# A change to a kernel

A Trainium2 kernel in raw Bass. Each change is traced through the code before it is run; then its result is given, and at the end why.

## The inputs

From the reference program:

~~~python
D_MODEL = 1024
BATCH = 1
SEQ = 256
DEPTH = 2
HEAD_DIM = 64
ROT_DIM = HEAD_DIM // 4
ROPE_THETA = 500000.0
EPS = 1e-6
Q_BLOCK = 128
A_HEADS = 4
IDX_HEADS = 8
IDX_DIM = 64
INDEX_TOPK = 256
B_HEADS = 4
MOBA_BLOCK = 256
MOBA_TOPK = 3
MOBA_Q_CHUNK = 16
C_HEADS = 4
C_VDIM = 2 * HEAD_DIM
D_FF = 2816
WIDTH_A = A_HEADS * HEAD_DIM
WIDTH_B = B_HEADS * HEAD_DIM
WIDTH_C = C_HEADS * C_VDIM
MIX_WIDTH = WIDTH_A + WIDTH_B + WIDTH_C
IN_SPLITS = (A_HEADS * HEAD_DIM, HEAD_DIM, HEAD_DIM, IDX_HEADS * IDX_DIM, IDX_DIM, IDX_HEADS,
             B_HEADS * HEAD_DIM, B_HEADS * HEAD_DIM, B_HEADS * HEAD_DIM,
             C_HEADS * 2 * HEAD_DIM, C_HEADS * 2 * HEAD_DIM, C_HEADS * C_VDIM,
             D_MODEL, D_MODEL, D_MODEL)
IN_WIDTH = sum(IN_SPLITS)
SSD_EXPAND = 2
SSD_D_INNER = SSD_EXPAND * D_MODEL
SSD_HEAD_DIM = 64
SSD_HEADS = SSD_D_INNER // SSD_HEAD_DIM
SSD_GROUPS = 4
SSD_HPG = SSD_HEADS // SSD_GROUPS
SSD_STATE = 128
SSD_CONV = 4
SSD_CHUNK = 128
def setup_inputs(seed=0):
    out = dict(first_inputs(seed))
    for name, value in second_inputs(seed + 1).items():
        if name != "x":
            out[name + "_2"] = value
    return out
def setup_inputs(seed=0):
    import zlib
    import numpy as np
    out = dict(_drawn_inputs(seed))
    spreads = {}
    factors = {'diff_subln_g': 3.215,
     'ln_ffn1_2': 5.673,
     'ln_mix_2': 3.231,
     'conv_b_2': 4.037,
     'ssd_norm_2': 19.364,
     'q_lora_norm_2': 8.0,
     'kv_lora_norm_2': 8.0,
     'q_norm_2': 8.0,
     'k_norm_2': 8.0,
     'ln_ffn2_2': 6.806,
     'd_skip_2': 8.0}
    for name, (base, spread) in spreads.items():
        noise = np.random.default_rng([zlib.crc32(name.encode()), seed]).standard_normal(out[name].shape)
        drawn = base * np.exp(spread * noise) if base else spread * noise
        out[name] = __import__('jax').numpy.asarray(drawn.astype(out[name].dtype))
    for name, factor in factors.items():
        out[name] = (out[name] * factor).astype(out[name].dtype)
    return out
~~~

## The kernel

This version passes the check below. Parts that the changes do not touch are left out, as marked.

~~~python
import math
import numpy as np
import concourse.bass as bass
from concourse import mybir
from contextlib import ExitStack
F32 = mybir.dt.float32
I32 = mybir.dt.int32
ALU = mybir.AluOpType
ACT = mybir.ActivationFunctionType
AX = mybir.AxisListType
P = 128
SEQ, D, DEPTH, FF = 256, 1024, 2, 2816
TT = SEQ // P
KD = D // P
# ... lines 15 to 19 left out
R32 = mybir.dt.float32r
HD = 64
I_H, C_H, CV, TOPK = 8, 4, 128, SEQ // 4
# ... lines 23 to 35 left out
KI2 = INNER // P
# ... lines 37 to 51 left out
def build_program(nc, t, out):
    ctx = ExitStack()
    with ctx:
        def sb(name, shape, dt=F32):
            return ctx.enter_context(nc.sbuf_tensor(name, shape, dt))
# ... lines 57 to 80 left out
        psum = ctx.enter_context(nc.psum_tensor("banks", [P, 8, 512], F32))
# ... lines 82 to 86 left out
        def place(name, at, *shape, dt=F32):
            assert at + int(np.prod(shape)) <= ARENA, (name, at)
            return nc.alloc_sbuf_tensor_at(name, [P, *shape], dt, offset=arena_at + 4 * at)
        landed = [sem(f"landed{i}") for i in range(RAW)]
        hi_made = sem("hi_made")
        lo_made = {"V": sem("lo_by_vector"), "G": sem("lo_by_gpsimd")}
        chunk_read = sem("chunk_read")
        filled = [sem(f"filled{i}") for i in range(8)]
        bank_read = [sem(f"bank_read{i}") for i in range(8)]
# ... lines 96 to 124 left out
        turned_high = sem("turned_high")
        act_vec = sem("act_vec")
        vec_act = sem("vec_act")
        KINDS = (0, 0, 1, 1)
# ... lines 129 to 144 left out
        class Banks:
# ... lines 146 to 155 left out
            def key(self, name):
                if name[0] == "<":
                    return self.layer - 1, name[1:]
                if name[0] == ">":
                    return self.layer + 1, name[1:]
                return self.layer, name
            def of(self, s, n):
                return s, n + sum(PER_LAYER[s][kind] for kind in KINDS[:self.layer])
            def begin(self, pe, name, pool="g", bank=None):
                if bank is None:
                    bank = self.next[pool] + (0 if pool == "g" else 4)
                    self.next[pool] = (self.next[pool] + 1) % 4
                if self.n[bank]:
                    pe.wait_ge(bank_read[bank], self.n[bank])
                self.n[bank] += 1
                assert self.key(name) not in self.at, name
                self.at[self.key(name)] = bank, self.n[bank], len(self.through)
                return psum[:, bank, :], filled[bank]
            def was_read(self, eng, name):
                eng.wait_ge(bank_read[self.at[self.key(name)][0]], self.at[self.key(name)][1])
            def was_filled(self, eng, name):
                eng.wait_ge(filled[self.at[self.key(name)][0]], self.at[self.key(name)][1])
# ... lines 178 to 188 left out
        def stream(sp, banks, chunks, extras, c0, c1):
            for c in range(c0, c1):
                for to, small, done in extras.get(c, ()):
                    sp.dma_start(to, small).then_inc(done, 16)
                src, kc, n = chunks[c]
                if c >= RAW:
                    sp.wait_ge(*banks.lo[c - RAW])
# ... lines 196 to 199 left out
        def second_parts(eng, banks, chunks, c):
            _, kc, n = chunks[c]
            eng.wait_ge(hi_made, c + 1)
            eng.tensor_tensor(w_lo[:, c % SPLIT, 0:kc * n], raw[:, c % RAW, 0:kc * n],
                              w_hi[:, c % SPLIT, 0:kc * n].bitcast(F32), ALU.subtract).then_inc(banks.lo[c][0], 1)
        def gpsimd_parts(pool, banks, chunks, c0, c1):
            for c in range(c0, c1):
                if banks.makers[c] == "G":
                    second_parts(pool, banks, chunks, c)
        class Split:
# ... lines 210 to 212 left out
            def upto(self, last):
                while self.c <= min(last, len(self.chunks) - 1):
                    c = self.c
                    _, kc, n = self.chunks[c]
                    if self.first:
                        self.eng.wait_ge(landed[c % RAW], self.banks.landed_at[c])
                        if c >= SPLIT:
                            self.eng.wait_ge(*self.banks.through[c - SPLIT])
                        self.eng.activation(w_hi[:, c % SPLIT, 0:kc * n], raw[:, c % RAW, 0:kc * n],
                                            ACT.Copy).then_inc(hi_made, 1)
                    elif self.banks.makers[c] == "V":
                        second_parts(self.eng, self.banks, self.chunks, c)
                    self.c += 1
            def read(self, name):
                bank, n, c = self.banks.at[self.banks.key(name)]
                self.upto(c + self.ahead)
                self.eng.wait_ge(filled[bank], n)
                return psum[:, bank, :], (bank_read[bank], n)
            def before(self, name):
                self.upto(self.banks.at[self.banks.key(name)][2] + self.ahead)
            def was_filled(self, name):
                self.before(name)
                self.banks.was_filled(self.eng, name)
            def was_read(self, name):
                self.before(name)
                self.banks.was_read(self.eng, name)
        def take(pe, banks, chunks):
            c = banks.chunks
            banks.chunks += 1
            _, kc, n = chunks[c]
            pe.wait_ge(*banks.lo[c])
# ... lines 244 to 250 left out
        def chunk_done(banks, mm, name):
            if name:
                bank, n, c = banks.at[banks.key(name)]
                mm.then_inc(filled[bank], 1)
# ... lines 255 to 260 left out
        def product(pe, banks, chunks, name, lhs, kt, ready=None, halves=False, between=None):
            k0 = 0
            while k0 < kt:
# ... lines 264 to 266 left out
                for i in range(TT):
# ... lines 268 to 273 left out
                    if i < TT - 1 and k0 + kc == kt:
                        bank = banks.at[banks.key(f"{name}.{i}")]
                        banks.at[banks.key(f"{name}.{i}")] = bank[0], bank[1], len(banks.through)
                        mm.then_inc(filled[bank[0]], 1)
# ... lines 278 to 284 left out
        def finish(steps):
            for _ in steps:
                pass
        def deep(pe, banks, chunks, name, lhs, kt, bank0=0, ready=None, between=None, mid=None, flip=0):
            bank = lambda half, i: bank0 + 2 * (half ^ flip) + i
            def part(chunk, k0, half):
# ... lines 291 to 294 left out
                for i in range(TT):
# ... lines 296 to 302 left out
                    if k0 + 2 == kt and (half, i) != (1, TT - 1):
                        at = banks.at[banks.key(f"{name}.{i}{half}")]
                        banks.at[banks.key(f"{name}.{i}{half}")] = at[0], at[1], len(banks.through)
                        mm.then_inc(filled[at[0]], 1)
# ... lines 307 to 323 left out
        def turn(pe, banks, name, tiles, pool="a", bank=None):
            ps, done = banks.begin(pe, name, pool, bank)
            for a, tile in enumerate(tiles):
                for i in range(TT):
                    n = tile(i).shape[1]
                    mm = pe.transpose(ps[0:n, a * SEQ + i * P:a * SEQ + (i + 1) * P], tile(i), ident)
            mm.then_inc(done, 1)
        def split_turned(sp_, v, name, hi, lo, k):
# ... lines 332 to 335 left out
            dve.tensor_tensor(o(lo), ps, o(hi).bitcast(F32), ALU.subtract).then_inc(read[0], 1)
        def norm_pe(pe, banks, n, update=None, js=range(4), ahead="", bank0=None):
            for j in js:
                if update and j % 2 == 0:
                    for i in range(TT):
                        banks.was_read(pe, f"{update}.{i}{j // 2}")
                turn(pe, banks, f"{ahead}hT{n}.{j}",
                     [lambda i, k=k: x[:, i, k * P:(k + 1) * P] for k in (2 * j, 2 * j + 1)],
                     bank=None if bank0 is None else bank0 + j)
        def high_turned(spa, name, hi, k, gain=None, first=False):
            if not first:
                spa.before(name)
            spa.banks.was_filled(spa.eng, name)
            ps = psum[:, spa.banks.at[spa.banks.key(name)][0], :]
            if gain is None:
                ins = spa.eng.activation(hi[:, k:k + 2, :].rearrange("p a b -> p (a b)"), ps, ACT.Copy)
            else:
                for a in range(2):
                    ins = spa.eng.activation(hi[:, k + a, :], ps[:, a * SEQ:(a + 1) * SEQ], ACT.Copy, scale=gain(k + a))
            ins.then_inc(turned_high, 1)
            spa.banks.highs += 1
            spa.banks.high_at[spa.banks.key(name)] = spa.banks.highs
        def low_turned(spv, name, hi, lo, k, gain=None):
            ps, read = spv.read(name)
            spv.eng.wait_ge(turned_high, spv.banks.high_at[spv.banks.key(name)])
            if gain is None:
                o = lambda d: d[:, k:k + 2, :].rearrange("p a b -> p (a b)")
                ins = spv.eng.tensor_tensor(o(lo), ps, o(hi).bitcast(F32), ALU.subtract)
            else:
                for a in range(2):
                    ins = spv.eng.scalar_tensor_tensor(lo[:, k + a, :], ps[:, a * SEQ:(a + 1) * SEQ], gain(k + a),
                                                       hi[:, k + a, :].bitcast(F32), ALU.mult, ALU.subtract)
            ins.then_inc(read[0], 1)
        def norm_act(spa, banks, n, gain, update=None, more=0):
# ... lines 370 to 383 left out
        def rsqrt_parts(v, ss, scale, out_, work):
# ... lines 385 to 389 left out
            for _ in range(3):
# ... lines 391 to 394 left out
        def rsqrt(v, ss, scale, out_, work):
            finish(rsqrt_parts(v, ss, scale, out_, work))
        rstd = stat[:, 2:4]
        def norm_dve(spv, v, banks, n, gain, update=None, factor=1.0, more=0):
# ... lines 399 to 404 stand in the diff
            rsqrt(v, stat[:, 0:2], 1.0 / D, rstd, (stat[:, 4:6], stat[:, 6:8]))
# ... lines 406 to 412 stand in the diff
            def ready(k):
                if k % 2 == 0:
                    banks.was_read(pe, f"hT{n}.{k // 2}")
            return ready
        FG = [(FF // 512 * 512, FF % 512)] + [(c0, 512) for c0 in range(0, FF - 511, 512)]
        act_hi = place("act_hi", 0, KF, SEQ, dt=R32)
        act_lo = place("act_lo", KF * SEQ, KF, SEQ, dt=R32)
        sg = place("sg", 2 * KF * SEQ, 2, TT, 512)
        act_tok = place("act_tok", 2 * KF * SEQ + 2048, 2, TT, 512)
        def ffn_chunks(gate, up, down, l, first):
            (g, gc), (u, uc) = gate, up
# ... lines 424 to 430 left out
        def ffn_pe(pe, banks, chunks, f, n, update=None, after=None, extra=None, hbank=None):
            h = (h_hi, h_lo)
            start_bank = 2 if f == 0 else 0
            banks.next["g"] = start_bank
            def up_name(j):
                return f"up{f}.{j}" if j else f"both{f}"
            def turn_acts(j):
                c0, width = FG[j]
                for q in range(width // 256):
                    if q == 0:
                        for i in range(TT):
                            banks.was_read(pe, f"{up_name(j)}.{i}")
# ... lines 443 to 448 stand in the diff
                    continue
# ... lines 450 to 457 stand in the diff
                elif k % 2 == 0:
                    banks.was_read(pe, f"actT{f}.0.0")
            down = deep(pe, banks, chunks, f"down{f}", (act_hi, act_lo), KF, ready=ready, between=after,
                        flip=0 if start_bank else 1)
            next(down)
            turn_acts(len(FG) - 1)
            finish(down)
        def ffn_act(spa, banks, f, n):
            act = spa.eng
            spa.before(f"hT{n}.3")
            act.wait_ge(*banks.of(rstd_made, n + 1))
            width = FG[0][1]
            for i in range(TT):
                ps, _ = spa.read(f"both{f}.{i}")
# ... lines 472 to 480 left out
        def ffn_dve(spv, v, banks, f, extra=None):
# ... lines 482 to 485 left out
            for j, (c0, width) in enumerate(FG):
                for i in range(TT):
                    if j:
                        ps, read = spv.read(f"up{f}.{j}.{i}")
                        spv.was_read(f"gate{f}.{j}.{i}")
# ... lines 491 to 495 left out
                    if j >= 2 and i == 0:
# ... lines 497 to 506 stand in the diff
        probs = place("probs", 20368, 2, 2, SEQ)
# ... lines 508 to 515 left out
        def scores_pe(pe, banks, s, step):
            for u, pairs in enumerate(step.maps):
                ps, done = banks.begin(pe, f"sc{s}.{u}", bank=4 + u)
# ... lines 519 to 521 left out
                mm.then_inc(done, 1)
        def turn_pe(pe, banks, s, step):
            if step.combined:
                pe.wait_ge(*banks.of(mixed_made, s + 1))
            else:
                pe.wait_ge(*banks.of(probs_made, s + 1))
            ps, done = banks.begin(pe, f"tp{s}", bank=6)
            for u in range(len(step.values)):
                for j in range(step.i + 1):
                    mm = pe.transpose(ps[:, u * SEQ + j * P:u * SEQ + (j + 1) * P],
                                      bufs.p[:, s % 2, u, j * P:(j + 1) * P], ident)
            mm.then_inc(done, 1)
        def values_pe(pe, banks, s, step):
            banks.was_read(pe, f"tp{s}")
            ps, done = banks.begin(pe, f"pv{s}", bank=7)
            for u, value in enumerate(step.values):
                for j in range(step.i + 1):
                    rhs = value(j)
                    n = rhs.shape[1]
                    mm = pe.matmul(ps[:, u * n:(u + 1) * n], bufs.pT[:, s % 2, u, j * P:(j + 1) * P], rhs,
                                   start=j == 0, stop=j == step.i)
            mm.then_inc(done, 1)
# ... lines 544 to 603 left out
        def copied(eng, to, ps, i, read):
            return eng.activation(to, ps, ACT.Copy, scale=rstd[:, i:i + 1]).then_inc(read[0], 1)
# ... lines 606 to 625 left out
        GATE_AT = (2, 3, 0, 1, 4, 5)
        Q_SCALE = {QA: (160, 5), QB: (170, 8), QC: (186, 8), KC: (202, 8)}
# ... lines 628 to 646 left out
        def q_scale(c0, i, h):
            at, nh = Q_SCALE[c0]
# ... lines 649 to 677 left out
        STEPS1 = 16
        def mix1_pe(pe, banks, chunks):
            h = (h_hi, h_lo)
            banks.next["g"] = 0
            gate_steps = [product(pe, banks, chunks, f"gg{j}", h, KD, halves=j >= 2) for j in range(6)]
            def main(j):
                finish(product(pe, banks, chunks, f"pj{j}", h, KD, h_ready(pe, banks, 1) if j == 0 else None,
                               between=(lambda: norm_pe(pe, banks, 1, "down0", (2, 3))) if j == 0 else None))
            def turn_qk(j, n, pool="a"):
                pe.wait_ge(*banks.of(laid, n))
                turn(pe, banks, f"tr{j}", QK[2 * j:2 * j + 2], pool)
            for j in range(3):
                main(j)
            for j in range(4):
                turn_qk(j, 1)
            main(3)
# ... lines 694 to 705 stand in the diff
            finish(gate_steps[0])
            finish(gate_steps[1])
            for j in (4, 5):
                banks.was_read(pe, f"tr{j}")
            steps = steps1()
            for s in range(STEPS1):
                if s in (4, 8):
                    for j in ((6, 8), (7, 9))[s == 8]:
                        banks.was_read(pe, f"tr{j}")
# ... lines 715 to 736 stand in the diff
            turn_o(3, 6)
            def ready(first):
                def wait(k):
                    if k % 2 == 0:
                        banks.was_read(pe, f"oT{(first + k) // 2}")
                return wait
            def turn_last():
                for s in range(STEPS1 - 4, STEPS1):
                    banks.was_read(pe, f"pv{s}")
                turn_o(0, 4)
            def turn_m(j, bank):
                pe.wait_ge(*banks.of(merged_half, j // 2 + 1))
                turn(pe, banks, f"mT{j}", [lambda i, k=k: merged_c[:, i, k * P:(k + 1) * P] for k in (2 * j, 2 * j + 1)],
                     bank=bank)
# ... lines 751 to 753 left out
            def ready_m(k):
                if k == 2:
                    turn_m(2, 0)
                    turn_m(3, 1)
# ... lines 758 to 764 stand in the diff
                        between=lambda: norm_pe(pe, banks, 2, "wo", (0, 1), bank0=4)))
        def mix1_act(spa, banks):
            act = spa.eng
            def main(j):
                c0, n = MG[j]
                for i in range(TT):
                    ps, read = spa.read(f"pj{j}.{i}")
                    copied(act, proj[:, i, c0:c0 + n], ps[:, 0:n], i, read)
# ... lines 773 to 776 left out
            def gate(j):
                at = 512 * GATE_AT[j]
                for i in range(TT):
                    ps, read = spa.read(f"gg{j}.{i}")
                    if j < 2:
                        act.activation(gates1[:, i, at:at + 512], ps, ACT.Sigmoid, scale=rstd[:, i:i + 1]).then_inc(read[0], 1)
                    else:
                        copied(act, gates1[:, i, at:at + 512], ps, i, read)
# ... lines 785 to 791 left out
            def value_squares(s, step):
                at = (s - 4) % 2 * C_H + (s - 4) // 2
                banks.was_read(act, f"pv{s}")
                act.activation(junk[:, at * CV:at * CV + CV], step.to[0], ACT.Square,
                               accum_out=c_squares[:, at:at + 1]).then_inc(squared, 1)
# ... lines 797 to 807 left out
            for i in range(TT):
# ... lines 809 to 815 left out
                main(4 + i)
                square(2 + i, 4 + i, (QC, KC)[i], 8)
            main(6)
            turned((4, 5))
            gate(0)
            gate(1)
            steps = steps1()
            for s in range(STEPS1 + 1):
                if s < STEPS1:
# ... lines 825 to 834 stand in the diff
                        value_squares(s - 2, steps[s - 2])
            high_turned(spa, "oT1", o_hi, 2)
            subg = lambda k: SUBG
            high_turned(spa, "oT2", o_hi, 4, subg)
            high_turned(spa, "oT3", o_hi, 6, subg)
            values_act(spa, banks, STEPS1 - 1, steps[STEPS1 - 1])
            high_turned(spa, "oT0", o_hi, 0)
# ... lines 842 to 850 left out
        def mix1_dve(spv, v, banks, m0):
            dve = spv.eng
            def lo(c):
                spv.upto(m0 + c)
# ... lines 855 to 898 left out
            for m, c0 in enumerate((KA, KI)):
                key = proj[:, :, c0:c0 + HD].unsqueeze(2).broadcast_to([P, TT, 2, HD])
# ... lines 901 to 947 left out
            steps = steps1()
# ... lines 949 to 1027 left out
        y_hi = place("y_hi", 0, KI2, SEQ, dt=R32)
        y_lo = place("y_lo", 10432, KI2, SEQ, dt=R32)
# ... lines 1030 to 1034 left out
        ys = place("ys", 22208, TT, D)
# ... lines 1036 to 1039 left out
        kT2 = place("kT2", 4096, 12, SEQ)
        probs2 = place("probs2", 0, 2, 2, SEQ)
# ... lines 1042 to 1050 stand in the diff
        DTB, ALOG, DSK = vecs[:, 384:416], vecs[:, 416:448], vecs[:, 448:480]
        both32 = lambda a: ssd_v[:, a:a + 64].rearrange("p (i h) -> p i h", i=TT)
# ... lines 1053 to 1066 left out
        STEPS2 = 8
# ... lines 1068 to 1111 left out
        def mix2_pe(pe, banks, chunks):
            h = (h_hi, h_lo)
            banks.next["g"] = 0
            ready = h_ready(pe, banks, 1)
# ... lines 1116 to 1124 left out
            def turn_x(g):
                pe.wait_ge(*banks.of(convolved, g + 3))
                for j in range(TT):
                    ps, done = banks.begin(pe, f"xs{g}{j}", "a")
                    for k in range(4):
                        mm = pe.transpose(ps[:, k * P:(k + 1) * P], xbcT[:, 4 * g + k, j * P:(j + 1) * P], ident)
                    mm.then_inc(done, 1)
            for p in range(6):
# ... lines 1133 to 1135 left out
                if p == 2:
                    pe.wait_ge(*banks.of(laid, 1))
                    ps, done = banks.begin(pe, "acum", "a")
                    for j in range(TT):
                        pe.matmul(ps[:, 32 * j:32 * j + 32], tri, dta[:, j, :], start=True, stop=True)
                    pe.matmul(ps[:, 64:96], ones[:, :], dta[:, 0, :], start=True, stop=True).then_inc(done, 1)
                if p == 4:
                    pe.wait_ge(*banks.of(convolved, 2))
                    for j in range(TT):
                        ps, done = banks.begin(pe, f"cb{j}", "a")
# ... lines 1146 to 1149 left out
                        mm.then_inc(done, 1)
                    ps, done = banks.begin(pe, "Bt", "a")
                    for g in range(GROUPS):
                        mm = pe.transpose(ps[:, g * P:(g + 1) * P], xbcT[:, 16 + g, 0:P], ident)
                    mm.then_inc(done, 1)
# ... lines 1155 to 1159 left out
            def state_of(g):
# ... lines 1161 to 1163 left out
                ps, done = banks.begin(pe, f"st{g}", "a")
                pe.matmul(ps, B_tok[:, g * P:(g + 1) * P], x_state[:, g % 2, :], start=True, stop=True).then_inc(done, 1)
            def off_of(g):
                banks.was_read(pe, f"st{g}")
                ps, done = banks.begin(pe, f"of{g}", "a")
                pe.matmul(ps, xbcT[:, 20 + g, P:SEQ], state[:, g % 2, :], start=True, stop=True).then_inc(done, 1)
# ... lines 1170 to 1188 left out
            for s in range(n + 2):
                if s < n:
                    g, j, hh = SCAN[s]
                    ps, done = banks.begin(pe, f"R{s}", bank=4 + s % 2)
# ... lines 1193 to 1196 left out
                    mm.then_inc(done, 1)
# ... lines 1198 to 1202 left out
                if s >= 2:
                    g, j, hh = SCAN[s - 2]
                    pe.wait_ge(*banks.of(maps_made, s - 1))
                    ps, done = banks.begin(pe, f"dg{s - 2}", bank=6 + s % 2)
# ... lines 1207 to 1210 left out
                    mm.then_inc(done, 1)
            def turn_y(qs):
                for q in qs:
                    pe.wait_ge(*banks.of(gated, q // 2 + 1))
                    turn(pe, banks, f"yT{q}", [lambda i, k=k: y[:, i, k * P:(k + 1) * P] for k in (2 * q, 2 * q + 1)])
            c = (c_hi, c_lo)
            for j in range(3):
                finish(product(pe, banks, chunks, f"uq{j}", c, 4))
                turn_y(range(2 * j, 2 * j + 2))
            turn_y((6, 7))
            for j in range(4):
# ... lines 1222 to 1228 stand in the diff
            for m, (buf, pes) in enumerate(((q2, q_pe), (kv2, k_pe))):
                step = QKW if m == 0 else 2 * P
                for p in range(4):
                    turn(pe, banks, f"qk{m}{p}", [lambda i, k=k: buf[:, i, k * step:k * step + P] for k in (2 * p, 2 * p + 1)])
                for p in range(2):
                    turn(pe, banks, f"qk{m}{4 + p}", [lambda i, k=k: pes[:, i, k * P:(k + 1) * P] for k in (2 * p, 2 * p + 1)])
            finish(so)
# ... lines 1236 to 1241 stand in the diff
                if s < STEPS2:
# ... lines 1243 to 1260 stand in the diff
                    turn_o(2)
                    turn_o(3)
                if k % 2 == 0:
                    banks.was_read(pe, f"oT{k // 2}")
            def turn_m(j):
                pe.wait_ge(*banks.of(merged_half, j // 2 + 1))
                turn(pe, banks, f"mT{j}", [lambda i, k=k: ys[:, i, k * P:(k + 1) * P] for k in (2 * j, 2 * j + 1)], bank=4 + j)
# ... lines 1268 to 1270 left out
            finish(deep(pe, banks, chunks, "ym", (o2_hi, o2_lo), KD, ready=ready_o, between=first_half))
            def ready_m(k):
                if k == 2:
                    turn_m(2)
                    turn_m(3)
                if k % 2 == 0:
# ... lines 1277 to 1283 stand in the diff
                act.wait_ge(*banks.of(conv_sums, j + 1))
                to = xbcT[:, 4 * XB[j]:4 * XB[j] + 4, :].rearrange("p a b -> p (a b)")
# ... lines 1286 to 1288 left out
            def narrow(i, name, c0, n):
                ps, read = spa.read(f"{name}.{i}")
                copied(act, tail[:, i, c0:c0 + n], ps[:, 0:n], i, read)
            narrow(0, "m0", 0, 512)
# ... lines 1293 to 1360 left out
            for j in range(3):
# ... lines 1362 to 1367 left out
                for q in (2 * j, 2 * j + 1):
                    high_turned(spa, f"yT{q}", y_hi, 2 * q, ssd_g)
            for q in (6, 7):
                high_turned(spa, f"yT{q}", y_hi, 2 * q, ssd_g)
# ... lines 1372 to 1376 left out
            for i in range(TT):
# ... lines 1378 to 1383 stand in the diff
            keys = lambda i: kv2[:, i, :].rearrange("p (h d) -> p h d", d=2 * P)[:, :, 0:NOPE]
# ... lines 1385 to 1387 left out
            for j in range(2):
                for i in range(TT):
                    ps, read = spa.read(f"gm{j}.{i}")
                    act.activation(ys[:, i, 512 * j:512 * j + 512], ps, ACT.Sigmoid, scale=rstd[:, i:i + 1]).then_inc(read[0], 1)
            for m, to in enumerate((qT2, kT2)):
                for p in range(6):
                    ps, read = spa.read(f"qk{m}{p}")
# ... lines 1395 to 1414 stand in the diff
            for i in range(TT):
                for j in (2, 3):
                    banks.was_read(act, f"gm{j}.{i}")
            for i in range(TT):
                act.activation(gates2[:, i, :], gates2[:, i, :], ACT.Sigmoid).then_inc(gates_done, 1)
            for j in range(4):
                high_turned(spa, f"mT{j}", m2_hi, 2 * j)
# ... lines 1422 to 1427 left out
        def mix2_dve(spv, v, banks, m0):
            dve = spv.eng
            def lo(c):
                spv.upto(m0 + c)
# ... lines 1432 to 1570 left out
            for j in range(3):
                ps, read = spv.read(f"uq{j}.1")
                v.link_read(dve.tensor_scalar(q2[:, 1, 512 * j:512 * j + 512], ps, rstd_q[:, 1:2], None, ALU.mult), read)
                lo((26, 27, 29)[j])
                for q in range(2 * j, 2 * j + 2):
                    low_turned(spv, f"yT{q}", y_hi, y_lo, 2 * q, ssd_g)
            for q in (6, 7):
                low_turned(spv, f"yT{q}", y_hi, y_lo, 2 * q, ssd_g)
            lo(32)
            dve.wait_ge(*banks.of(squares, 12))
            v.link(dve.tensor_reduce(stat[:, 142:144], stat[:, 144:152].rearrange("p (i a) -> p i a", i=TT), AX.X, ALU.add))
            rsqrt(v, stat[:, 142:144], 1.0 / INNER, rstd_y, (stat[:, 4:6], stat[:, 6:8]))
# ... lines 1583 to 1591 stand in the diff
            lo(35)
            rt = [tmp2[:, 512 * m:512 * m + 512].rearrange("p (i h d) -> p i h d", i=TT, d=32) for m in range(4)]
# ... lines 1594 to 1624 left out
            steps = steps2()
            for s in range(STEPS2 + 1):
                if s < STEPS2:
                    scores_dve(spv, v, banks, s, steps[s])
                if s >= 1:
                    mixed_dve(spv, v, s - 1, steps[s - 1])
            for j in range(4):
                low_turned(spv, f"oT{j}", o2_hi, o2_lo, 2 * j)
            for half in range(2):
                for i in range(TT):
                    ps, read = spv.read(f"ym.{i}{half}")
                    dve.wait_ge(*banks.of(gates_done, i + 1))
                    part = slice(512 * half, 512 * half + 512)
# ... lines 1638 to 1645 stand in the diff
        ang, turns, sn = ang[:, :], turns[:, :], sn[:, :]
        def rope_angles(dve, v):
            v.link(dve.memset(ones[:, :], 1.0))
            dve.wait_ge(io, 16 * 3)
            v.link(dve.memset(late_mask[:, 0:P], 0.0))
            v.link(dve.tensor_copy(late_mask[:, P:SEQ], cmask))
            v.link(dve.tensor_copy(posf[:, :, :], pos[:, :, :]))
            for i in range(TT):
                for m, (a0, n) in enumerate(((0, 8), (8, 32))):
                    v.link(dve.tensor_scalar(ang[:, i * 40 + a0:i * 40 + a0 + n],
                                             const[:, C_FREQ + a0:C_FREQ + a0 + n],
                                             posf[:, m, i:i + 1], None, ALU.mult))
            v.link(dve.tensor_scalar(turns, ang, 1.0 / (2 * math.pi), 12582912.0, ALU.mult, ALU.add))
            v.link(dve.tensor_scalar(turns, turns, 12582912.0, None, ALU.subtract))
            c1 = 6.28125
            c2 = float(np.round((2 * math.pi - c1) * 2 ** 21) / 2 ** 21)
            c3 = float(np.float32(2 * math.pi - c1 - c2))
            for c in (c1, c2, c3):
                v.link(dve.scalar_tensor_tensor(ang, turns, -c, ang, ALU.mult, ALU.add))
            dve.tensor_scalar(ang, ang, 3.1415925, -3.1415925, ALU.min, ALU.max).then_inc(rope_args, 1)
        def rope_tables(dve, v):
            dve.wait_ge(rope_sines, 2)
            v.link(dve.tensor_tensor(sn, sn, sn, ALU.mult))
            v.link(dve.tensor_scalar(rope[:, 0, :, :].rearrange("p a b -> p (a b)"), sn, -2.0, 1.0, ALU.mult, ALU.add))
        def gain(n):
            return lambda k: cols[:, 0, n * KD + k:n * KD + k + 1]
# ... lines 1672 to 1678 stand in the diff
        def gain_rows(L):
            l = slice(L % DEPTH, L % DEPTH + 1)
            if KINDS[L] == 0:
                return [(rows[0:24, 0, :], t["norm_g"][l].rearrange("o n (k p) -> (o n k) p", p=P), first_gains),
                        (rows[24:25, 0, :], t["diff_subln_g"][l], first_gains)]
            return [(rows[0:KD, 0, :], t["ln_ffn1_2"][l].rearrange("o (k p) -> (o k) p", p=P), first_gains)]
        chunks, makers, start, mixer_at, last_at, extras = [], [], [], [], [], {}
        for L in range(LAYERS):
            l = slice(L % DEPTH, L % DEPTH + 1)
            if KINDS[L] == 0:
# ... lines 1689 to 1703 left out
        banks = Banks(makers, landed_counts(chunks))
        def enter(L):
            banks.layer = L
            bufs.p, bufs.pT = ((probs, probsT), (probs2, probsT2))[KINDS[L]]
        with nc.Block() as block:
            @block.tensor
            def _(pe):
                enter(0)
                pe.wait_ge(const_in, 16)
                for half in range(2):
                    pe.wait_ge(x_in[half], 16)
                    norm_pe(pe, banks, 0, js=(2 * half, 2 * half + 1))
                def turn_gains(L, name):
                    n = N_GAINS[L]
# ... lines 1718 to 1743 stand in the diff
            def _(sp):
                sp.dma_start(const[:, 0:P], t["const"][:, 0:P]).then_inc(const_in, 16)
# ... lines 1746 to 1749 left out
                for to, src, done in gain_rows(0):
                    sp.dma_start(to, src).then_inc(done, 16)
# ... lines 1752 to 1755 left out
                for L in range(LAYERS):
                    enter(L)
                    stream(sp, banks, chunks, extras, max(start[L], 4), last_at[L] + 2)
                    if L < LAYERS - 1:
                        for name in ("gains0", "gains1") if KINDS[L] else ("<next_gains",) if L else ("gains",):
                            banks.was_filled(sp, name)
                        for to, src, done in gain_rows(L + 1):
                            sp.dma_start(to, src).then_inc(done, 16)
# ... lines 1764 to 1770 left out
                sp.wait_ge(io, 16 * 7)
            @block.gpsimd
# ... lines 1773 to 1782 stand in the diff
                for L in range(LAYERS):
                    enter(L)
                    banks.was_read(act, "<next_gains" if L else "gains")
# ... lines 1786 to 1791 left out
                    if KINDS[L] == 0:
                        norm_act(spa, banks, 1, gain(1), "down0")
                        mix1_act(spa, banks)
                        norm_act(spa, banks, 2, gain(2), "wo")
# ... lines 1796 to 1802 stand in the diff
            @block.vector
            def _(dve):
                v = Chain(dve, v_step)
                spv = Split(dve, banks, chunks, False)
                def gains_in(L, name):
                    n = N_GAINS[L]
                    ps, read = spv.read(name)
                    v.link_read(dve.tensor_copy(cols[:, 0, 0:n], ps[:, 0:n]), read)
                enter(0)
                gains_in(0, "gains")
# ... lines 1813 to 1825 stand in the diff
                        norm_dve(spv, v, banks, 2, gain(2), "wo", 1.0)
# ... lines 1827 to 1833 stand in the diff
def kernel(**inputs):
# ... lines 1835 to 1847 left out
~~~

## The check

Each version is built for the chip and then run in the instruction-level simulator with its race detector on. The run must end, and the outputs must be finite and agree with the reference within bounds. A version can fail by a data race, a semaphore race, a deadlock, NaN or inf, wrong values, a read of memory that it has not written, or a refusal by the build. The simulator fills memory that was never written with NaN and refuses most reads of bytes that still belong to an earlier tile. The race detector takes semaphore waits and drains, with what follows from them, as order. Queue order serves between TensorE's matmuls and transposes, except in the row-tile case below; on another engine it does not order a compute instruction's write after an earlier compute instruction's read, whatever the distance. It also counts as data races, when nothing orders them, two engines on one PSUM bank and 32-partition quadrant, reads included; two matmuls from different row tiles of one tiling mode into one bank and quadrant; and two Pool instructions in which different Q7 cores both read or both write the same 16 partitions, the cores being counted from each operand's start partition. A wait on an engine's compute instruction covers its earlier compute instructions. Most reads of SBUF or PSUM bytes last written under another tensor's name are refused, padding included.

## Change 1, to the kernel above

~~~diff
--- before.py
+++ after.py
@@ -399,6 +399,8 @@
             for half in range(2):
                 if update:
                     residual(spv, update, factor, half)
+                    if half:
+                        spv.upto(banks.at[banks.key(f"hT{n}.2")][2] + 2)
                 for j in (2 * half, 2 * half + 1):
                     low_turned(spv, f"hT{n}.{j}", h_hi, h_lo, 2 * j, gain)
             spv.eng.wait_ge(*banks.of(squares, 2 * (n + 1) + more))
@@ -406,7 +408,12 @@
             spv.eng.sem_inc(rstd_made, 1)
         def residual(spv, name, factor, half):
             for i in range(TT):
-                ps, read = spv.read(f"{name}.{i}{half}")
+                if half:
+                    spv.banks.was_filled(spv.eng, f"{name}.{i}{half}")
+                    bank, n, _ = spv.banks.at[spv.banks.key(f"{name}.{i}{half}")]
+                    ps, read = psum[:, bank, :], (bank_read[bank], n)
+                else:
+                    ps, read = spv.read(f"{name}.{i}{half}")
                 to = x[:, i, half * 512:half * 512 + 512]
                 spv.eng.scalar_tensor_tensor(to, ps, factor, to, ALU.mult, ALU.add).then_inc(read[0], 1)
         def h_ready(pe, banks, n):
@@ -443,6 +450,8 @@
                     turn(pe, banks, f"actT{f}.{j}.{q}",
                          [lambda i, k=k: act_tok[:, j % 2, i, k * P:(k + 1) * P] for k in (2 * q, 2 * q + 1)])
             for j in range(len(FG)):
+                if extra and j in extra:
+                    extra[j]()
                 if j == 0:
                     finish(product(pe, banks, chunks, up_name(0), h, KD, h_ready(pe, banks, n),
                                    between=(lambda: norm_pe(pe, banks, n, update, (2, 3), bank0=hbank)) if update else None))
@@ -450,8 +459,6 @@
                 finish(product(pe, banks, chunks, f"gate{f}.{j}", h, KD))
                 finish(product(pe, banks, chunks, up_name(j), h, KD))
                 turn_acts(j - 1)
-                if j == 2 and extra:
-                    extra()
             def ready(k):
                 if k % 2 == 0 and k < FG[0][0] // P:
                     banks.was_read(pe, f"actT{f}.{1 + k // 4}.{k % 4 // 2}")
@@ -497,10 +504,10 @@
                         banks.was_filled(dve, f"actT{f}.{j - 2}.{FG[j - 2][1] // 256 - 1}")
                     dve.scalar_tensor_tensor(act_tok[:, j % 2, i, 0:width], up, rstd[:, i:i + 1],
                                              sg[:, j % 2, i, 0:width], ALU.mult, ALU.mult).then_inc(read[0], 1)
+                if extra and j in extra:
+                    extra[j]()
                 if j:
                     parts_of(j - 1)
-                if j == 2 and extra:
-                    extra()
             parts_of(len(FG) - 1)
         def broadcast(row):
             return row.partition_broadcast(P)
@@ -694,12 +701,15 @@
             for j in range(4):
                 banks.was_read(pe, f"tr{j}")
             for i in range(TT):
+                steps = product(pe, banks, chunks, f"pj{4 + i}", h, KD, halves=True)
                 for p in range(4):
                     for u in range(2):
                         ps, done = banks.begin(pe, f"ix{i}{p}{u}", bank=4 + 2 * (p % 2) + u)
                         pe.matmul(ps[:, 0:(i + 1) * P], qk(4 + p, HD * u)[:, i * P:(i + 1) * P],
                                   qk(3, HD * u)[:, 0:(i + 1) * P], start=True, stop=True).then_inc(done, 1)
-                main(4 + i)
+                    if p:
+                        next(steps)
+                finish(steps)
             main(6)
             turn_qk(4, 2)
             turn_qk(5, 2)
@@ -715,22 +725,24 @@
                 scores_pe(pe, banks, s, steps[s])
                 if s % 4 < 3:
                     next(gate_steps[2 + s // 4])
-                else:
+                elif s < STEPS1 - 1:
                     finish(gate_steps[2 + s // 4])
                 if s in (2, 6):
                     for j in ((6, 8), (7, 9))[s == 6]:
                         turn_qk(j, 3, "g")
+                    banks.next["g"] ^= 2
                 if s >= 1:
                     turn_pe(pe, banks, s - 1, steps[s - 1])
                 if s >= 2:
                     values_pe(pe, banks, s - 2, steps[s - 2])
+            finish(gate_steps[5])
             def turn_o(j, bank):
                 turn(pe, banks, f"oT{j}", [lambda i, k=k: o1[:, i, k * P:(k + 1) * P] for k in (2 * j, 2 * j + 1)], bank=bank)
-            turn_pe(pe, banks, STEPS1 - 1, steps[STEPS1 - 1])
-            values_pe(pe, banks, STEPS1 - 2, steps[STEPS1 - 2])
             for s in range(4):
                 banks.was_read(pe, f"pv{s}")
             turn_o(1, 4)
+            turn_pe(pe, banks, STEPS1 - 1, steps[STEPS1 - 1])
+            values_pe(pe, banks, STEPS1 - 2, steps[STEPS1 - 2])
             pe.wait_ge(*banks.of(laid, 4))
             turn_o(2, 5)
             values_pe(pe, banks, STEPS1 - 1, steps[STEPS1 - 1])
@@ -758,7 +770,7 @@
                 if k % 2 == 0:
                     banks.was_read(pe, f"mT{k // 2}")
             o = lambda k: (o_hi[:, k:k + 4, :], o_lo[:, k:k + 4, :])
-            finish(deep(pe, banks, chunks, "yb", o(2), 2, 0, ready(2), mid=turn_last))
+            finish(deep(pe, banks, chunks, "yb", o(2), 2, 0, ready(2), mid=turn_last, flip=1))
             finish(deep(pe, banks, chunks, "ya", o(0), 2, 4, ready(0)))
             finish(deep(pe, banks, chunks, "yc", o(4), 4, 0, ready(4), between=first_half))
             finish(deep(pe, banks, chunks, "wo", (m_hi, m_lo), KD, 4, ready=ready_m,
@@ -825,10 +837,12 @@
                     probs_act(spa, s, steps[s])
                 if s in (2, 6):
                     turned(((6, 8), (7, 9))[s == 6])
-                if s % 4 == 3:
+                if s % 4 == 3 and s < STEPS1 - 1:
                     gate(2 + s // 4)
                 if s >= 1:
                     turned_act(spa, banks, s - 1, steps[s - 1])
+                if s == STEPS1 - 1:
+                    gate(5)
                 if s >= 2:
                     values_act(spa, banks, s - 2, steps[s - 2])
                     if steps[s - 2].combined:
@@ -1042,9 +1056,9 @@
         probsT2 = place("probsT2", 1024, 2, 2, SEQ)
         gates2 = place("gates2", 2048, TT, D)
         o2 = place("o2", 7872, TT, D)
-        o2_hi = place("o2_hi", 0, KD, SEQ, dt=R32)
+        o2_hi = place("o2_hi", 12480, KD, SEQ, dt=R32)
         o2_lo = place("o2_lo", 10432, KD, SEQ, dt=R32)
-        m2 = place("m2", 12480, TT, D)
+        m2 = place("m2", 18624, TT, D)
         m2_hi = place("m2_hi", 14528, KD, SEQ, dt=R32)
         m2_lo = place("m2_lo", 16576, KD, SEQ, dt=R32)
         QN, KN = vecs[:, 0:QKW], vecs[:, QKW:2 * QKW]
@@ -1222,7 +1236,7 @@
                 finish(product(pe, banks, chunks, f"kv{j}", (c_hi[:, 4:6, :], c_lo[:, 4:6, :]), 2))
             for j in range(2):
                 finish(product(pe, banks, chunks, f"gm{j}", h, KD))
-            so = deep(pe, banks, chunks, "so", (y_hi, y_lo), KI2, ready=lambda k: banks.was_read(pe, f"yT{k // 2}"))
+            so = deep(pe, banks, chunks, "so", (y_hi, y_lo), KI2, ready=lambda k: banks.was_read(pe, f"yT{k // 2}"), flip=1)
             for _ in range(5):
                 next(so)
             pe.wait_ge(*banks.of(laid, 2))
@@ -1236,6 +1250,10 @@
             for m in range(2):
                 for p in range(6):
                     banks.was_read(pe, f"qk{m}{p}")
+            def turn_o(j):
+                for s in (2 * j, 2 * j + 1):
+                    banks.was_read(pe, f"pv{s}")
+                turn(pe, banks, f"oT{j}", [lambda i, k=k: o2[:, i, k * P:(k + 1) * P] for k in (2 * j, 2 * j + 1)], bank=4 + j)
             steps = steps2()
             gate_steps = [product(pe, banks, chunks, f"gm{j}", h, KD, halves=True) for j in range(2, 4)]
             for s in range(STEPS2 + 1):
@@ -1243,18 +1261,16 @@
                     scores_pe(pe, banks, s, steps[s])
                     if s % 4 < 3:
                         next(gate_steps[s // 4])
-                    else:
+                    elif s < STEPS2 - 1:
                         finish(gate_steps[s // 4])
+                if s == STEPS2:
+                    finish(gate_steps[1])
+                    turn_o(0)
+                    turn_o(1)
                 if s >= 1:
                     turn_pe(pe, banks, s - 1, steps[s - 1])
                 if s >= 2:
                     values_pe(pe, banks, s - 2, steps[s - 2])
-            def turn_o(j):
-                for s in (2 * j, 2 * j + 1):
-                    banks.was_read(pe, f"pv{s}")
-                turn(pe, banks, f"oT{j}", [lambda i, k=k: o2[:, i, k * P:(k + 1) * P] for k in (2 * j, 2 * j + 1)], bank=4 + j)
-            turn_o(0)
-            turn_o(1)
             values_pe(pe, banks, STEPS2 - 1, steps[STEPS2 - 1])
             def ready_o(k):
                 if k == 2:
@@ -1277,7 +1293,7 @@
                     banks.was_read(pe, f"mT{k // 2}")
             finish(deep(pe, banks, chunks, "wo", (m2_hi, m2_lo), KD, ready=ready_m,
                         between=lambda: norm_pe(pe, banks, 2, "wo", (0, 1))))
-        def mix2_act(spa, banks):
+        def mix2_act(spa, banks, m0):
             act = spa.eng
             def silu(j):
                 spa.before(f"xbT{j}.1")
@@ -1378,6 +1394,7 @@
                 for m in range(3):
                     spa.was_read(f"uq{m}.{i}")
                 act.activation(tmp2[:, QKW * MH * i:QKW * MH * (i + 1)], q2[:, i, :], ACT.Square).then_inc(squared, 1)
+                spa.upto(m0 + 33 + i)
             for i in range(TT):
                 for j in range(4):
                     spa.was_read(f"kv{j}.{i}")
@@ -1395,20 +1412,24 @@
                     act.activation(to[:, 2 * p:2 * p + 2, :].rearrange("p a b -> p (a b)"), ps, ACT.Copy,
                                    scale=qk_g if m == 0 and p < 4 else 1.0).then_inc(read[0], 1)
             steps = steps2()
+            def gate(j):
+                for i in range(TT):
+                    ps, read = spa.read(f"gm{2 + j}.{i}")
+                    copied(act, gates2[:, i, 512 * j:512 * j + 512], ps, i, read)
             for s in range(STEPS2 + 1):
                 if s < STEPS2:
                     probs_act(spa, s, steps[s])
-                    if s % 4 == 3:
-                        j = s // 4
-                        for i in range(TT):
-                            ps, read = spa.read(f"gm{2 + j}.{i}")
-                            copied(act, gates2[:, i, 512 * j:512 * j + 512], ps, i, read)
+                    if s == 3:
+                        gate(0)
+                if s == STEPS2:
+                    high_turned(spa, "oT0", o2_hi, 0)
+                    high_turned(spa, "oT1", o2_hi, 2)
                 if s >= 1:
                     turned_act(spa, banks, s - 1, steps[s - 1])
+                if s == STEPS2 - 1:
+                    gate(1)
                 if s >= 2:
                     values_act(spa, banks, s - 2, steps[s - 2])
-            high_turned(spa, "oT0", o2_hi, 0)
-            high_turned(spa, "oT1", o2_hi, 2)
             values_act(spa, banks, STEPS2 - 1, steps[STEPS2 - 1])
             high_turned(spa, "oT2", o2_hi, 4)
             high_turned(spa, "oT3", o2_hi, 6)
@@ -1583,9 +1604,10 @@
             Q = q2[:, :, :].rearrange("p i (h d) -> p i h d", d=QKW)
             pair = lambda ap: ap.rearrange("p (i h) -> p i h", i=TT)
             area = lambda m: pair(stat[:, 32 + 32 * m:48 + 32 * m])
+            lo(33)
             dve.wait_ge(*banks.of(squared, 6))
             v.link(dve.tensor_reduce(pair(q_rs), tmp2[:, :].rearrange("p (i h d) -> p i h d", i=TT, d=QKW), AX.X, ALU.add))
-            lo(33)
+            lo(34)
             rsqrt(v, pair(q_rs), 1.0 / QKW, pair(q_rs), (area(1), area(2)))
             Qr = Q[:, :, :, NOPE:]
             v.link(dve.tensor_tensor(Qr, Qr, spread(QR, MH, ROPE2), ALU.mult))
@@ -1638,8 +1660,8 @@
                     v.link_read(dve.tensor_tensor(m2[:, i, part], ps, gates2[:, i, part], ALU.mult), read)
                     v.link(dve.tensor_tensor(ys[:, i, part], ys[:, i, part], m2[:, i, part], ALU.add))
                 dve.sem_inc(merged_half, 1)
-            for j in range(4):
-                low_turned(spv, f"mT{j}", m2_hi, m2_lo, 2 * j)
+                for j in (2 * half, 2 * half + 1):
+                    low_turned(spv, f"mT{j}", m2_hi, m2_lo, 2 * j)
         ang = place("ang", 20000, TT * 40)
         turns = place("turns", 20096, TT * 40)
         sn = place("sn", 20192, TT * 40)
@@ -1672,7 +1694,7 @@
         def ffn_makers(chunks):
             return ["GV"[c > 1 and c % 2 == 0] for c in range(len(chunks))]
         def mixer_makers(chunks):
-            return ["V"] * len(chunks)
+            return ["GV"[c != 1] for c in range(len(chunks))]
         LAYERS = 2 * DEPTH
         N_GAINS = (25, 25, KD, KD)
         GAINS_IN = (32, 64, 80, 96)
@@ -1718,26 +1740,25 @@
                     pe.wait_ge(first_gains, GAINS_IN[L])
                     ps, done = banks.begin(pe, name, "a" if L else "g")
                     pe.transpose(ps[:, 0:n], rows[0:n, 0, :], ident[0:n, 0:n]).then_inc(done, 1)
-                def early():
+                def turn_rows():
                     pe.wait_ge(*banks.of(params, 16 * 9))
                     for m, n in enumerate((120, 48)):
-                        ps, done = banks.begin(pe, f"gains{m}", bank=4 + m)
+                        ps, done = banks.begin(pe, f"gains{m}", "a")
                         pe.transpose(ps[:, 0:n], rows[0:n, m, :], ident[0:n, 0:n]).then_inc(done, 1)
-                    norm_pe(pe, banks, 1, "down0", (0, 1))
                 turn_gains(0, "gains")
                 for L in range(LAYERS):
                     enter(L)
                     update = "<down1" if L else None
                     last = L == LAYERS - 1
+                    ffn_pe(pe, banks, chunks, 0, 0, update, after=lambda: norm_pe(pe, banks, 1, "down0", (0, 1)),
+                           extra={5: turn_rows} if KINDS[L] else None)
                     if KINDS[L] == 0:
-                        ffn_pe(pe, banks, chunks, 0, 0, update, after=lambda: norm_pe(pe, banks, 1, "down0", (0, 1)))
                         mix1_pe(pe, banks, chunks)
                     else:
-                        ffn_pe(pe, banks, chunks, 0, 0, update, after=early)
                         mix2_pe(pe, banks, chunks)
                     ffn_pe(pe, banks, chunks, 1, 2, "wo",
                            after=(lambda: None) if last else (lambda: norm_pe(pe, banks, 0, "down1", (0, 1), ">")),
-                           extra=None if last else (lambda: turn_gains(L + 1, "next_gains")),
+                           extra=None if last else {3: lambda: turn_gains(L + 1, "next_gains")},
                            hbank=None if KINDS[L] else 4)
                 assert banks.chunks == len(chunks)
             @block.sync
@@ -1773,10 +1794,10 @@
             def _(pool):
                 for L in range(LAYERS):
                     enter(L)
-                    gpsimd_parts(pool, banks, chunks, start[L], mixer_at[L])
+                    gpsimd_parts(pool, banks, chunks, start[L], mixer_at[L] + 2)
                     if KINDS[L] == 0:
                         mix1_pool(pool, banks)
-                    gpsimd_parts(pool, banks, chunks, mixer_at[L], start[L + 1])
+                    gpsimd_parts(pool, banks, chunks, mixer_at[L] + 2, start[L + 1])
             @block.scalar
             def _(act):
                 spa = Split(act, banks, chunks, True)
@@ -1796,7 +1817,7 @@
                     else:
                         spa.was_read("gains0")
                         norm_act(spa, banks, 1, gain(1), "down0")
-                        mix2_act(spa, banks)
+                        mix2_act(spa, banks, mixer_at[L])
                         norm_act(spa, banks, 2, gain(2), "wo", 8)
                     ffn_act(spa, banks, 1, 2)
                 spa.upto(len(chunks))
@@ -1813,13 +1834,13 @@
                 for L in range(LAYERS):
                     enter(L)
                     norm_dve(spv, v, banks, 0, gain(0), "<down1" if L else None, 0.5)
-                    ffn_dve(spv, v, banks, 0, None if L else (lambda: rope_angles(dve, v)))
-                    if L == 0:
-                        rope_tables(dve, v)
-                    if KINDS[L]:
+                    def rows_in():
                         for m, n in enumerate((120, 48)):
                             ps, read = spv.read(f"gains{m}")
                             v.link_read(dve.tensor_copy(cols[:, m, 0:n], ps[:, 0:n]), read)
+                    ffn_dve(spv, v, banks, 0, {5: rows_in} if KINDS[L] else None if L else {2: lambda: rope_angles(dve, v)})
+                    if L == 0:
+                        rope_tables(dve, v)
                     norm_dve(spv, v, banks, 1, gain(1), "down0", 0.5)
                     if KINDS[L] == 0:
                         mix1_dve(spv, v, banks, mixer_at[L])
@@ -1827,7 +1848,7 @@
                     else:
                         mix2_dve(spv, v, banks, mixer_at[L])
                         norm_dve(spv, v, banks, 2, gain(2), "wo", 1.0, 8)
-                    ffn_dve(spv, v, banks, 1, None if L == LAYERS - 1 else (lambda: gains_in(L + 1, "next_gains")))
+                    ffn_dve(spv, v, banks, 1, None if L == LAYERS - 1 else {3: lambda: gains_in(L + 1, "next_gains")})
                 for half in range(2):
                     residual(spv, "down1", 0.5, half)
                 spv.upto(len(chunks))
~~~

### Trace

1. The hunks, in order.
 - `norm_dve`/`residual`: half 1 waits on `filled` without `upto`; a new `spv.upto(... hT{n}.2 ... + 2)` follows.
 - `ffn_pe`/`ffn_dve`: `extra` becomes a dict. PE calls it at the top of trip j, DVE before `parts_of(j - 1)`.
 - `mix1_pe`: `pj4`, `pj5` are stepped by halves between the `ix` products (banks 4 to 7).
 - Steps1: `gg5` finishes after the loop, `next["g"] ^= 2` at s = 2 and 6, `oT1` goes before `tp15`; `yb` gets `flip=1`.
 - `mix1_act`: `gate(5)` after `turned_act(14)`.
 - Arena: `o2_hi` 0 to 12480, `m2` 12480 to 18624.
 - `mix2_pe`: `so` flipped, `gm3` finished at s = 8, `oT0`, `oT1` ahead of `tp7`. `mix2_act` matches, with `upto(m0 + 33 + i)`.
 - `mix2_dve`: `lo(33)`, `lo(34)` earlier; `mT` lows inside the half loop.
 - `mixer_makers`: chunk 1 goes to G; Pool runs to `mixer_at[L] + 2`.
 - `gains0/1`: pool "a", at j = 5 of the first FFN; `next_gains` at j = 3; `rope_angles` stays at trip 2, now before `parts_of(1)`.

2. `residual` half 1. Can DVE wait on `filled` for a product whose low parts it has not made? In `deep`, a part ends a bank at `k0 + 2 == kt`, and `yb` with kt = 2 runs both halves and has a `mid` call. This indicates that a chunk carries both halves. The entry for `{name}.{i}0` is `len(banks.through)`, the chunk then in progress. Half 0 still goes through `spv.read`, so `upto(c + ahead)` includes it, and `hT{n}.1` is read after that. Under this reading half 1 needs no further low parts. The body of `deep` is left out, so the place of `between` is not certain. The last `residual(spv, "down1", 0.5, half)` calls have the same shape, with `spv.upto(len(chunks))` after.

3. `spv.upto(c + 2)` waits `hi_made` for chunk c+2. ACT makes high parts in `high_turned` through `spa.before`, before it waits for `hT{n}.2`. ACT must reach c+2 before it stops on `rstd_made`, so its `ahead` must be at least 2. The value is left out. The residual precedes this wait, so ACT's wait for `hT{n}.2` cannot be blocked by it.

4. FFN extras. `FG` is (2560,256) and then 0, 512, 1024, 1536, 2048, so j runs 0 to 5. Key 5 is the last trip. The pool "a" order with `turn_rows` is A0, A1.0, A1.1, A2.0, A2.1, A3.0, A3.1, g0, g1, A4.0, A4.1, A5.0, A5.1. With four banks, g0 and g1 replace A2.0 and A2.1, read by DVE at j = 3. A4 replaces A3, read at j = 4. A5 replaces g0 and g1, which `rows_in` reads at j = 5 before `parts_of(4)`. There is no cycle.
 `rows_in` overwrites `cols`, which `low_turned` read for `hT0`. Vector queue order is not enough for that, but DVE has since waited on `up5`. PE reached it after `was_read(hT0.*)`, the semaphore those reads increment. ACT's gain reads are covered by `turned_high`.
 PE waits `params` at j = 5 instead of in the down product. The chunk of those `extras` is left out, so this stays open as a possible hang.
 `next_gains` at j = 3: PE's place is in fact the same (end of trip 2, start of trip 3). DVE reads it before `parts_of(2)`. A3.1 is the next user of that bank, at PE trip 4. That closes.

5. `pj4`/`pj5` by halves. Do three `next` calls exceed the generator? The widths of `pj4` and `pj5` are left out; at 512 they are the same as the gates `gg2` to `gg5` over KD, which take three `next` calls and `finish`. Chunk waits: the `ix` entries carry `len(through)`, so a `spv.read`/`spa.read` of an `ix` makes the chunk PE takes next. Banks 4 to 7 and pool "g" are disjoint.

6. Steps1 banks. From `next["g"] = 0`, pj0..6 use 14 begins, so gg0 has 2,3; gg1 0,1; gg2 2,3. At s = 2, tr6 and tr8 take 0,1; the XOR then gives gg3 0,1, read before it by the `was_read` at s = 4. At s = 6, tr7 and tr9 take 2,3 (gg2 was read by ACT at s = 3). After the XOR gg4 takes 2,3 and gg5 0,1. `yb` flipped starts in 2,3, free sooner than gg5's banks.
 `gate(5)`: ACT at s = 15 waits gg5. PE first issues `values_pe(13)`, which needs tp13 and pv12 read, both at ACT's s = 14. It needs nothing from ACT past `gate(5)`. `oT1` in bank 4 waits for sc15.0, read in trip 15; tp15 does not wait on `oT1`. No cycle.

7. Steps2. gm3: `next` at s = 4, 5, 6, `finish` at s = 8. ACT's `gate(1)` at s = 7 needs PE past `values_pe(5)`, which needs tp5 and pv4, both read by ACT's s = 6. Then `turn_o(0)`, `turn_o(1)` need pv0..3 and sc7 read. ACT reads oT0, oT1 before tp7, matching PE. DVE reads them after the loop and PE does not wait on that before tp7.

8. Arena. `o2_hi` is 2048 words, 12480 to 14528, the upper half of `y_lo` (10432 to 14528). Is `y_lo` still being read? ACT writes only after `oT0` is filled, which PE issues after `finish(so)`. A semaphore carries that order. Projections written before `so` ends and read after it could not have shared `y_lo`. The old place covered `probs2` and `probsT2`, live for tp7 and pv7; the new one does not. `o2_lo` ends at 12480, so they abut.
 `m2` is 18624 to 20672 and `m2_lo` ends at 18624; `ys` starts at 22208, so the arena holds it. DVE writes `m2` after `ym` is filled, when PE has finished every attention read. Some placements are left out. The printed `probs` and `ang` overlaps belong to the other kind of layer.

9. `mT` lows in the half loop. For half 0, DVE waits `mT0`, `mT1`, turned by PE after `merged_half` 1, incremented just before. PE has by then taken the chunks of `ym`, and `spv.read` made those first. `m2` no longer lies on `o2_hi`, which PE may still be reading for half 1.

10. `upto(m0 + 33 + i)` and `lo(33)`, `lo(34)`. ACT makes high part 33 at the latest right after its first square, and 34 after the second. DVE's `lo(33)` waits for 33 only, and neither square needs anything DVE does after `lo(33)`, since the `uq` reads precede. The ring waits are on chunks around the kv products; the sizes are left out, but no cycle is printed.

11. Pool's chunk 1. `second_parts` waits `hi_made` c+1, and ACT had waited `through[c - SPLIT]`. The operands are SBUF. Pool runs chunk `mixer_at + 1` before `mix1_pool`; DVE skips it by `makers`. Each chunk has one maker, so the counts in `banks.lo` stay single-sourced.

12. Weighing. No race, bad operand or wrong value is found. What remains is a hang through unseen numbers: the `params` chunk, `ahead`, and the place of `between`. The riskiest new access is ACT's early write of `o2_hi` over `y_lo`, closed by `finish(so)` ahead of `turn_o(0)` and the wait on `oT0`. The forecast is that the version passes, with deadlock the likeliest failure.

Verdict before the run: it passes the check (chance of passing: 80 in 100).

### Result

The version passed the check. It also gave the right result on a Trainium2 chip.

## Why change 1 passed

A near version failed with a data race:

~~~text
RaceCondition: Single-core race (core 0)
WRITE(o2_hi_103) without proper synchronization with prior op READ(probs2_99) which is PE instruction #7811, but this WRITE is only synchronized with PE instructions through #7810.
Prior Instruction I-9296 :  PE Matmult wait:S[bank_read6]>=100 out=[dt.float32@banks_set+3072:[[4096, 128], [1, 128]]] in=[dt.float32@const_set:[[552, 128], [1, 128]], dt.float32@probs2_99_set+512:[[1024, 128], [1, 128]]] start_tensor_calc=True stop_tensor_calc=True is_transpose=True tile_size=(128, 128) tile_position=(0, 0) 
[cut]
~~~

From that version to this one:

~~~diff
--- before.py
+++ after.py
@@ -1057,7 +1057,7 @@
         gates2 = place("gates2", 2048, TT, D)
         o2 = place("o2", 7872, TT, D)
-        o2_hi = place("o2_hi", 0, KD, SEQ, dt=R32)
+        o2_hi = place("o2_hi", 12480, KD, SEQ, dt=R32)
         o2_lo = place("o2_lo", 10432, KD, SEQ, dt=R32)
-        m2 = place("m2", 12480, TT, D)
+        m2 = place("m2", 18624, TT, D)
         m2_hi = place("m2_hi", 14528, KD, SEQ, dt=R32)
         m2_lo = place("m2_lo", 16576, KD, SEQ, dt=R32)
~~~

The easiest place to break is ACT's early write of `o2_hi`. At `if s == STEPS2` the change puts `turn_o(0)` and `turn_o(1)` ahead of `turn_pe(pe, banks, s - 1, ...)`. ACT likewise runs `high_turned` for `oT0` and `oT1` before `turned_act`. Its wait on `oT1` covers PE only through that turn, while tp7 comes next.

The near version kept `o2_hi` at 0, over `probs2` (words 0 to 1024). Step 7 uses slot 7 % 2 = 1, words 512 to 1024, and `high_turned(spa, "oT1", o2_hi, 2)` writes those same words. The message agrees: a transpose reads `probs2_99_set+512` into `banks_set+3072`, which is bank 6, and it is PE #7811 while the write is ordered only through #7810. The likely pair is oT1's copy and tp7. The rule, from the check's text and the message: a wait orders the earlier PE work, not the next instruction.

`place("o2_hi", 12480, ...)` ends the overlap. Those words are the upper half of `y_lo`; `finish(so)` precedes `turn_o(0)`, so the wait on oT0 covers its readers. They were also m2's, hence `m2` at 18624, from m2_lo's end to 20672, below `ys`.

In the original kernel, both turns followed tp7 on PE.

The trace in hindsight. Step 8 decided it: the old place "covered `probs2` and `probsT2`, live for tp7 and pv7; the new one does not". That is the near version's fault, and the `finish(so)` order closes the new place.

Step 9 is false in "`m2` no longer lies on `o2_hi`". Before the change they were at 12480 and 0, 2048 words each, and did not overlap. The new `o2_hi` takes m2's former words, so `m2` had to move.

Steps 2, 3, 4, 5 and 10 leaned on left-out lines: `deep`'s body, `ahead`, the `params` chunk, the widths and the ring sizes. The pass settles that none of them hangs or races in this version in the simulator, and the chip run gave the right result.

To carry over. When a copy out of PSUM is moved ahead of the last steps of a loop, check whether its destination shares arena words with buffers those steps still read, slot by slot, and which PE instruction the copy's wait really reaches.
